# A change to a kernel

A Trainium2 kernel in raw Bass. Each change is traced through the code before it is run; then its result is given, and at the end why.

## The inputs

From the reference program:

~~~python
D_MODEL = 1024
BATCH = 1
SEQ = 256
DEPTH = 4
DEC_BATCH = 8
DEC_SEQ = 16
PAST_LEN = 128
CHUNK = 64
N_META = 16
N_MIXERS = 3
N_A = (DEPTH + N_MIXERS - 1) // N_MIXERS
N_B = (DEPTH + N_MIXERS - 2) // N_MIXERS
N_C = DEPTH // N_MIXERS
N_HEADS = 16
N_KV_HEADS = 4
HEAD_DIM = D_MODEL // N_HEADS
GROUP = N_HEADS // N_KV_HEADS
IDX_HEADS = 8
IDX_DIM = 64
TOP_K_MAX = 256
Q_BLOCK = 128
NEG_INF = -1e30
N_BUCKETS = 32
MAX_DISTANCE = 128
D_RNN = D_MODEL
LRU_BLOCKS = 4
LRU_BLOCK = D_RNN // LRU_BLOCKS
CONV_B = 4
LRU_C = 8.0
CONV_C = 3
D_FF = -(-8 * D_MODEL // (3 * 256)) * 256
RMS_EPS = 1e-6
kernel_name = "hybrid_dsa_rglru_shortconv_stream_step"
~~~

The reference program's inputs, by name, type and shape:

~~~text
x_prompt: float32 [1, 256, 1024]
x_sample: float32 [8, 16, 1024]
cache_k: float32 [2, 8, 128, 4, 64]
cache_v: float32 [2, 8, 128, 4, 64]
cache_kidx: float32 [2, 8, 128, 64]
state_h: float32 [1, 8, 1024]
state_conv_b: float32 [1, 8, 3, 1024]
state_conv_c: float32 [1, 8, 2, 1024]
meta_tokens: float32 [16, 1024]
rel_bias: float32 [32, 16]
norm_mix: float32 [4, 1024]
norm_ffn: float32 [4, 1024]
norm_final: float32 [1024]
a_wq: float32 [2, 1024, 1024]
a_wk: float32 [2, 1024, 256]
a_wv: float32 [2, 1024, 256]
a_wo: float32 [2, 1024, 1024]
a_wiq: float32 [2, 1024, 512]
a_wik: float32 [2, 1024, 64]
a_wiw: float32 [2, 1024, 8]
b_wy: float32 [1, 1024, 1024]
b_by: float32 [1, 1024]
b_wx: float32 [1, 1024, 1024]
b_bx: float32 [1, 1024]
b_conv_w: float32 [1, 4, 1024]
b_conv_b: float32 [1, 1024]
b_wr: float32 [1, 4, 256, 256]
b_br: float32 [1, 1024]
b_wi: float32 [1, 4, 256, 256]
b_bi: float32 [1, 1024]
b_lam: float32 [1, 1024]
b_wo: float32 [1, 1024, 1024]
b_bo: float32 [1, 1024]
c_win: float32 [1, 1024, 3072]
c_conv_w: float32 [1, 3, 1024]
c_wo: float32 [1, 1024, 1024]
f_wg: float32 [4, 1024, 2816]
f_wu: float32 [4, 1024, 2816]
f_wd: float32 [4, 2816, 1024]
~~~

## The kernel

This version passes the check below. Parts that the changes do not touch are left out, as marked.

~~~python
from contextlib import ExitStack
import numpy as np
import concourse.bass as bass
from concourse import mybir
F32 = mybir.dt.float32
F32R = mybir.dt.float32r
BF16 = mybir.dt.bfloat16
ALU = mybir.AluOpType
ACT = mybir.ActivationFunctionType
D = 1024
CH = D // 128
META, SEQ = 16, 256
NP_TOK = META + SEQ
NB, NQ, PAST = 8, 16, 128
# ... lines 15 to 20 left out
CHUNK = 64
EPS = 1e-6
KEYS_S = PAST + NQ
KEYS_A = META + 2 * CHUNK
KEYS_B = NP_TOK
TOPK_P, TOPK_S = 64, 36
ROUNDS_P = TOPK_P // 8
PAD_S = -TOPK_S % 8
# ... lines 29 to 46 left out
    return k, sum(1 for kd, _ in REC[:k] if kd != "g")
# ... lines 48 to 51 left out
C_ID, C_DUP, C_D16, C_BSEL = 0, 128, 256, 272
NCONST = 280
# ... lines 54 to 56 left out
    runs = []
# ... lines 58 to 66 left out
LAYER_OF_A = [0, 3]
U_WO, U_WO_R = 17, 20
def core_groups(a):
    groups = []
    for gp in range(2):
        for t, r0 in ((0, 0), (0, 2), (1, 0), (1, 2)) if gp == 0 else ((0, 0), (1, 0), (0, 2), (1, 2)):
            groups.append([("prompt", gp, (t, gi, r)) for r in (r0, r0 + 1) for gi in range(2)])
        for half in range(2):
            groups.append([("sample", gp, 4 * half + b) for b in range(4)])
        if a == 0:
            groups.append([("meta", gp, 0)])
    return groups
GROUPS = [core_groups(a) for a in range(2)]
ITEMS = [[it for g in GROUPS[a] for it in g] for a in range(2)]
N_IT = [len(i) for i in ITEMS]
IB = [0, N_IT[0]]
# ... lines 83 to 90 stand in the diff
    at, k = [], 0
    for its in GROUPS[a]:
        kind, _, what = its[0]
        for s in range(len(its)):
            if kind == "meta" or (kind == "prompt" and what[0]):
                at.append((k, 0, True))
                k += 1
            else:
                at.append((k, s % 2, s % 2 == 1))
                k += s % 2
    return at, k
USE, N_USE = zip(*[turn_uses(a) for a in range(2)])
UB = [0, N_USE[0]]
# ... lines 104 to 112 stand in the diff
        for its in GROUPS[a]:
            kind, of, what = its[0]
            if of != gp:
                continue
            if kind == "prompt":
                og.append((k + what[0], what[2] == 2))
                k += 2 if what[0] and what[2] else 0
# ... lines 120 to 125 left out
LAG_NORM, LAG_TURN, LAG_COPY, LAG_PV, LAG_HI, LAG_LO = 1, 3, 4, 5, 6, 7
# ... lines 127 to 141 left out
def program(nc, w_all, x_t, params, consts, rel_t, st_b, st_h, st_c, ck_t, cki_t, cv,
            y_t, k_t, v_t, ki_t, h_o, cb_o, cc_o):
    ctx = ExitStack()
    with ctx:
        cursor = [nc.sbuf_base if not callable(nc.sbuf_base) else nc.sbuf_base()]
        cursor[0] = (cursor[0] + 63) // 64 * 64
        def at(name, shape, dt, offset):
            return nc.alloc_sbuf_tensor_at(name, shape, dt, offset=offset)
# ... lines 150 to 152 left out
        def sb(name, shape, dt=F32):
            t = at(name, shape, dt, cursor[0])
            cursor[0] += size(shape, dt)
            return t
        class Region:
            def __init__(self, start, nbytes):
                self.at, self.end = start, start + nbytes
            def sb(self, name, shape, dt=F32):
                t = at(name, shape, dt, self.at)
                self.at += size(shape, dt)
                assert self.at <= self.end, (name, self.at - self.end)
                return t
        def sem(name):
            return ctx.enter_context(nc.semaphore(name))
        x = sb("x", [128, CH, T])
        ra = cursor[0]
        a_hi, a_lo = sb("a_hi", [128, CH, T], F32R), sb("a_lo", [128, CH, T], F32R)
        rb = cursor[0]
        b_hi, b_lo = sb("b_hi", [128, CH, T], F32R), sb("b_lo", [128, CH, T], F32R)
        buf_bytes = cursor[0] - rb
        raw = sb("raw", [128, RING, 1024])
# ... lines 174 to 181 stand in the diff
        cst = sb("cst", [128, NCONST])
        ones = sb("ones", [128, 128])
        ident_b = sb("ident_b", [128, 128], BF16)
# ... lines 185 to 191 left out
        h0a = sb("h0a", [128, CH, NB])
        small = sb("small", [128, 12, CH])
        kiw = sb("kiw", [128, T])
# ... lines 195 to 201 stand in the diff
        rel_row = sb("rel_row", [16, RELW])
        rh = cursor[0]
# ... lines 204 to 211 stand in the diff
        kz = R.sb("kz", [128, 2, 2, NP_TOK])
        k_s = R.sb("k_s", [128, NB, 2, KEYS_S])
        v_tok = R.sb("v_tok", [128, 5, 256])
        v_c = R.sb("v_c", [128, NB, 256])
# ... lines 216 to 224 stand in the diff
        qi_t = R.sb("qi_t", [128, 4, SEQ])
        qi_blk = R.sb("qi_blk", [128, NB, 128])
        kiz = R.sb("kiz", [128, 2, NP_TOK])
        NR = 4
        relu_p = [R.sb(f"relu_p{n}", [128, 2 * KEYS_A]) for n in range(NR)]
        relu_s = [R.sb(f"relu_s{n}", [128, KEYS_S]) for n in range(2)]
        w_blk = R.sb("w_blk", [128, NB, 128])
        w_exp = R.sb("w_exp", [128, 128])
        half_b, pt_bytes = CH * T * 2, 3 * 512 * 4
        assert pt_bytes <= half_b
        full_b = size([128, CH, T], F32)
        pt = [[at("pt00", [128, 3, 512], F32, rb + half_b), at("pt01", [128, 3, 512], F32, rb + full_b + half_b)],
              [at("pt10", [128, 3, 512], F32, ra), at("pt11", [128, 3, 512], F32, ra + pt_bytes)]]
        R = Region(rtemp, 4 * T * 4)
        NL = 5
        lg = [R.sb(f"lg{n}", [128, NP_TOK]) for n in range(NL)]
        nmx = R.sb("nmx", [128, 8])
        esum = R.sb("esum", [128, 8])
        rinv = R.sb("rinv", [128, 8])
        squared = [gate_s, up_s, silu_s, hid_s, sqsum, sq, std, rstd]
        yg = at("yg", [128, CH, T], F32, ra)
        R = Region(rh, hbytes)
# ... lines 247 to 255 left out
        R = Region(rh, hbytes)
# ... lines 257 to 261 left out
        bank = [ctx.enter_context(nc.psum_tensor(f"bank{n}", [128, 512], F32)) for n in range(8)]
# ... lines 263 to 266 left out
        unit_used = sem("unit_used")
# ... lines 268 to 272 left out
        ss_done = sem("ss_done")
        std_ready = sem("std_ready")
        rstd_ready = sem("rstd_ready")
        silu_ready = sem("silu_ready")
        hid_ready = sem("hid_ready")
        hid_hi = sem("hid_hi")
# ... lines 279 to 285 stand in the diff
        set_up = sem("set_up")
        consts_made = sem("consts_made")
        pool_set = sem("pool_set")
# ... lines 289 to 295 left out
        relu_done = sem("relu_done")
        summed = sem("summed")
        wsum_done = sem("wsum_done")
# ... lines 299 to 311 stand in the diff
        rows_set, tap_ready = sem("rows_set"), sem("tap_ready")
        xc_fed = sem("xc_fed")
        gate_out = sem("gate_out")
# ... lines 315 to 325 left out
        def width(item):
            kind, _, what = item
            return (KEYS_A, KEYS_B)[what[0]] if kind == "prompt" else KEYS_S if kind == "sample" else META
        def turned(item):
            kind, _, what = item
            if kind == "prompt":
                return [META, META + 128] if what[0] else [META]
            return [0]
        def dense_bank(a, k):
# ... lines 335 to 344 stand in the diff
            return CH * (n - 1) + m
        def out_bank(t0, m):
            return bank[4 + m] if m < 4 else bank[(t0 + 16 + m) % 4]
        def aff(i, k, c):
            return c if i is None else i * k + c
        C0 = [0, 0, 0, META]
# ... lines 351 to 368 left out
        def out_views(a, g, dst):
            kind, gp, what = GROUPS[a][g][0]
            ps = bank[6 + OUT[a][g][0] % 2]
            rows = [slice(0, 64), slice(64, 128)]
# ... lines 373 to 383 left out
        def backwards(v):
            n = v.shape[-1]
            return bass.AP(v.tensor, offset=v.offset + n - 1, ap=[list(v.ap[0]), [-1, n]])
        block = ctx.enter_context(nc.Block())
        @block.sync
        def _(sp):
            def load(i, u, k):
# ... lines 391 to 393 left out
                src = w_all[u] if i is None else w_all[bass.ds(i * k + u, 1)].rearrange("o p n -> (o p) n")
                sp.dma_start(raw[:, s, :], src).then_inc(raw_in[s], 16)
# ... lines 396 to 401 left out
            for dst, src in ((cst, consts), (stb, st_b), (sth, st_h), (stc, st_c)):
                sp.dma_start(dst[:], src).then_inc(in_small, 16)
# ... lines 404 to 411 left out
            def load_halves(w):
                for n in range(8):
# ... lines 414 to 416 left out
                    src = w_all[m:m + 2, :, c:c + 512].rearrange("o p n -> p o n")
                    sp.dma_start(raw[:, u % RING, :].rearrange("p (o n) -> p o n", o=2), src).then_inc(raw_in[u % RING], 16)
# ... lines 419 to 424 left out
            for m in (0, 4):
                sp.wait_ge(y_ready, m + 2)
                sp.dma_start(y_t[:, m:m + 2, :], yg[:, m:m + 2, META:T]).then_inc(y_out, 16)
            sp.wait_ge(y_out, 16 * 4)
        @block.gpsimd
        def _(pool):
            pool.memset(ones[:], 1.0).then_inc(pool_set, 1)
            pool.memset(eps_c[:], EPS).then_inc(pool_set, 1)
            def zeros_of_scores():
                for v in (w_blk, kiz, qi_blk):
                    pool.memset(v[:], 0.0).then_inc(zeroed, 1)
# ... lines 436 to 450 stand in the diff
                for pr in range(2):
                    pool.dma_start(bias_s[:, pr, :], bass.AP(scratch.tensor, offset=8 * pr * RELW + RELW - 1 - (REL - PAST) - (KEYS_S - 1),
                                   ap=[[RELW, 8], [1, NQ], [1, KEYS_S]])).then_inc(in_bias, 16)
                    pool.dma_start(bias_m[:, pr, :], bass.AP(scratch.tensor, offset=8 * pr * RELW + RELW - 1 - REL - (META - 1),
                                   ap=[[RELW, 8], [1, NQ], [1, META]])).then_inc(in_bias, 16)
                pool.dma_start(v_c[:], cv[a]).then_inc(in_bias, 16)
            def load_keys(a):
                pool.dma_start(ki_s[0:64, :, 0:PAST], cki_t[a]).then_inc(in_cache, 16)
                pool.dma_start(ki_s[64:128, :, 0:PAST], cki_t[a]).then_inc(in_cache, 16)
                for pr in range(2):
                    pool.dma_start(k_s[:, :, pr, 0:PAST], ck_t[a][:, pr]).then_inc(in_cache, 16)
            def squares(n, m, tile):
                if tile is not None:
                    pool.wait_ge(evacuated, tile + 1)
                if m == 0:
                    pool.wait_ge(ss_done, n)
                    pool.tensor_tensor(sqsum[:], x[:, m, :], x[:, m, :], ALU.mult).then_inc(acc_ready, 1)
                else:
                    pool.wait_ge(acc_ready, acc_count(n, m))
                    pool.tensor_tensor(sq[:], x[:, m, :], x[:, m, :], ALU.mult).then_inc(sq_ready, 1)
                    pool.wait_ge(sq_ready, acc_count(n, m) - n + 1)
                    pool.tensor_tensor(sqsum[:], sqsum[:], sq[:], ALU.add).then_inc(acc_ready, 1)
            def histories(rows, first, step_, width, n):
# ... lines 474 to 498 stand in the diff
                pool.wait_ge(in_small, 64)
                pool.tensor_copy(xe[:, :, XC_P:XCW].rearrange("p c (b w) -> p c b w", b=NB)[:, :, :, 0:3], stb[:]).then_inc(rows_set, 1)
                pool.wait_ge(rows_set, 2)
                def tap(m):
# ... lines 503 to 506 left out
                    pool.tensor_scalar(cv1[:, m % 2, 0:n], xe[:, m, 0:n], par[:, P_CW, m:m + 1], par[:, P_CB, m:m + 1],
                                       ALU.mult, ALU.add).then_inc(tap_ready, 1)
# ... lines 509 to 534 left out
            for v in few:
# ... lines 536 to 541 left out
                pool.tensor_copy(rel_row[:, RELW - c - n:RELW - c], rel_sb[:, b:b + 1].to_broadcast([16, n])).then_inc(pool_set, 1)
            pool.wait_ge(pool_set, 4 + len(runs))
            pool.dma_start(scratch, rel_row[:]).then_inc(rel_out, 16)
# ... lines 545 to 551 stand in the diff
                    if a:
                        pool.wait_ge(unit_used, UNIT0[l])
                        zeros_of_scores()
# ... lines 555 to 561 stand in the diff
                    for gi in range(2):
                        rows = slice(64 * gi, 64 * gi + 64)
                        pool.dma_start(k_t[a][rows, :, 0:NP_TOK], kz[rows, gi, :, :]).then_inc(out_sem, 16)
                    for pr in range(2):
# ... lines 566 to 572 stand in the diff
                if l == 2:
                    pool.wait_ge(conv_ready, 3 * CH)
                    pool.tensor_copy(hist_c[:], histories(ce, CC_P, CC_S, 2, 1 + NB)).then_inc(hist, 1)
# ... lines 576 to 584 left out
        def _(pe):
            def unit(i, u, k, blocks, rhs, c0, ps, first, last, fed_from=None, cols=128, done=True, half=None, after=None):
# ... lines 587 to 590 left out
                for n, (b, kc) in enumerate(blocks):
# ... lines 592 to 596 left out
                    mm = pe.matmul(out, wl, hi[:, kc, c0:T], start=False, stop=(last and n == len(blocks) - 1))
                    if done and n == len(blocks) - 1:
                        mm.then_inc(unit_used, 1)
                    elif half is not None and n == len(blocks) - 1:
                        mm.then_inc(half, 1)
# ... lines 602 to 607 left out
            def sum_squares(n):
# ... lines 609 to 612 left out
                pe.matmul(bank[4][:, 0:T], ones[:], sqsum[:], start=True, stop=True).then_inc(ss_done, 1)
# ... lines 614 to 636 left out
            def attention(l, a):
# ... lines 638 to 696 left out
                def values_by_token():
# ... lines 698 to 700 left out
                    for n in range(5):
                        for ch in range(2):
                            col = 256 * (n % 2) + 128 * ch
                            if n < 2:
                                src = v_f[:, ch, META + 128 * n:META + 128 * n + 128]
                            else:
                                src = v_p[:, ch, 4 * (n - 2):4 * (n - 2) + 4, :].rearrange("p b k -> p (b k)")
                            mm = pe.transpose(bank[5 + n // 2][:, col:col + 128], src, ident)
                    mm.then_inc(vt_done, 1)
# ... lines 710 to 717 left out
                def dense(k, b):
# ... lines 719 to 735 left out
                    mm = pe.matmul(out, wl, hi[:, kc, c0:T], start=False, stop=(kc == ends[1]))
                    if b == 7:
                        mm.then_inc(unit_used, 1)
                    elif k >= 4 and b == 3:
                        mm.then_inc(half_done, 1)
                def logits(n):
                    kind, gp, what = ITEMS[a][n]
                    keys = width(ITEMS[a][n])
                    if n < 2:
                        pe.wait_ge(evacuated, t0 + 12 + n)
                    else:
                        pe.wait_ge(lg_ready, IB[a] + n - 1)
# ... lines 748 to 755 stand in the diff
                        pe.wait_ge(evacuated, t0 + 9 + 4 * gp + 4)
                        pe.matmul(ps, sel_b[:, b, :], mask[2][:, 0:KEYS_S], start=True, stop=False)
                        mm = pe.matmul(ps, q_blk[:, gp, b, :], k_s[:, b, gp, :], start=False, stop=True)
                    else:
                        for gi in range(2):
                            mm = pe.matmul(ps, q_blk[:, gp, NB, :], kz[:, gi, gp, 0:META], start=(gi == 0), stop=(gi == 1))
                    mm.then_inc(lg_done, 1)
                def turn(n):
                    k, h, ends = USE[a][n]
                    g, s = GROUP_OF[a][n], slot_of(a, n)
                    if h == 0:
                        if k >= 2:
                            pe.wait_ge(pt_copied, UB[a] + k - 1)
# ... lines 769 to 779 stand in the diff
                        mm = pe.transpose(ps[:, 256:384], few[f % 2][:], ident)
                    if ends:
                        mm.then_inc(tr_done, 1)
                def values(g):
                    kind, gp, what = GROUPS[a][g][0]
# ... lines 785 to 812 stand in the diff
                    mm.then_inc(pv_done, 1)
                for n in range(N_IT[a] + LAG_PV + 1):
                    if n < N_IT[a]:
                        logits(n)
                    for k, b in DENSE[a][n]:
                        dense(k, b)
                    if 0 <= n - LAG_TURN < N_IT[a]:
                        turn(n - LAG_TURN)
                    for g, e in enumerate(LAST[a]):
                        if e + LAG_PV == n:
                            values(g)
                pe.wait_ge(o_ready, OB[a] + N_OUT[a])
                pe.wait_ge(lg_ready, IB[a] + N_IT[a])
# ... lines 826 to 876 left out
            for c in range(3):
                for n, v in enumerate((sqsum, gate_s)):
                    mm = pe.matmul(bank[4][:, 8 * c:8 * c + 8], v[:, META + 128 * c:META + 128 * c + 128], ones[:, 0:8],
# ... lines 880 to 886 left out
        def _(act):
# ... lines 888 to 929 left out
            def ffn(l):
# ... lines 931 to 934 left out
                with act.Fori(0, FCH // 2) as i:
                    for j in range(2):
# ... lines 937 to 941 left out
                        dst = h_hi[:, bass.ds(i * 2 + j, 1), c0:T].rearrange("p o t -> p (o t)")
# ... lines 943 to 946 left out
            def attention(l, a):
# ... lines 948 to 952 left out
                def relu(r):
                    act.wait_ge(sc_done, 20 * a + r + 1)
                    src = bank[6 + r % 2]
                    if r < 12:
# ... lines 957 to 959 left out
                        keys = 2 * KEYS_A if r < 4 else KEYS_B
                        dst = relu_p[s % NR][:, 0:keys]
                    else:
                        b = 8 * a + r - 12
                        if b >= 2:
                            act.wait_ge(wsum_done, b - 1)
                        keys = KEYS_S
                        dst = relu_s[b % 2][:]
                    nc.scalar.activation(dst, src[:, 0:keys], ACT.Relu).then_inc(relu_done, 1)
# ... lines 969 to 977 left out
                def exp(n):
                    keys = width(ITEMS[a][n])
                    act.wait_ge(lg_ready, IB[a] + n + 1)
                    b8 = n % 8
                    nc.scalar.activation(lg[n % NL][:, 0:keys], lg[n % NL][:, 0:keys], ACT.Exp, bias=nmx[:, b8:b8 + 1],
                                         scale=-1.0, accum_out=esum[:, b8:b8 + 1]).then_inc(ex_done, 1)
                def copies(n):
                    k = USE[a][n][0]
                    kind, gp, what = ITEMS[a][n]
                    g, s = GROUP_OF[a][n], slot_of(a, n)
                    p, ps = pt[gp][buffer_of(a, g)], bank[4 + k % 2]
# ... lines 989 to 1004 stand in the diff
                    act.wait_ge(pv_done, GB[a] + g + 1)
                    if g < 2:
                        act.wait_ge(out_sem, 16 * OUTS[l])
                    for src, dst in out_views(a, g, b_hi):
                        ins = nc.scalar.activation(dst, src, ACT.Copy)
                    ins.then_inc(o_hi, 1)
                start = [step_of(a, k, 0) for k in range(8)]
                for n in range(N_IT[a] + LAG_HI):
                    if 0 <= n - LAG_COPY < N_IT[a] and USE[a][n - LAG_COPY][2]:
                        copies(n - LAG_COPY)
                    for g, e in enumerate(LAST[a]):
# ... lines 1016 to 1023 left out
            def recurrent(l):
                u0, t0 = UNIT0[l], TILE0[l]
                c4, nc4 = par2[:, 2, :], par2[:, 3, :]
                def gelu(m):
                    act.wait_ge(evacuated, t0 + rec_unit("y", m)[1] + 1)
                    nc.scalar.activation(y_b[:, m, :], y_b[:, m, :], ACT.Gelu_apprx_tanh, bias=par[:, P_BY, m:m + 1]).then_inc(gelu_ready, 1)
                def biased(m):
                    act.wait_ge(evacuated, t0 + rec_unit("x", m)[1] + 1)
                    for v in (xe[:, m, 3:XC_P], xe[:, m, XC_P:XCW].rearrange("p (b w) -> p b w", b=NB)[:, :, 3:XC_S]):
                        nc.scalar.activation(v, v, ACT.Identity, bias=par[:, P_BX, m:m + 1]).then_inc(xb_ready, 1)
                def high(m):
                    act.wait_ge(conv_ready, m + 1)
                    nc.scalar.activation(b_hi[:, m, :], xc[:, m, :], ACT.Copy).then_inc(conv_hi, 1)
                def gate(w):
                    act.wait_ge(unit_used, u0 + rec_unit("g", w)[0] + 1)
# ... lines 1039 to 1112 left out
        def _(dve):
# ... lines 1114 to 1186 left out
            def attention(l, a):
# ... lines 1188 to 1200 left out
                def indexer_q(j):
# ... lines 1202 to 1205 left out
                    for par_, p in enumerate(rows):
                        c = 64 * par_ + NQ * j
                        ins = nc.vector.tensor_tensor(qi_blk[p, :, c:c + NQ], streams(ps[p, S0:T]), streams(rstd[p, S0:T]), ALU.mult)
# ... lines 1209 to 1212 left out
                for par_, p in enumerate(rows):
                    ins = nc.vector.tensor_copy(kiz[p, par_, :], bank[4][p, 0:NP_TOK])
                ins.then_inc(aux_ready, 1)
                for par_ in range(2):
                    ins = nc.vector.tensor_tensor(
# ... lines 1218 to 1227 left out
                diag = bass.AP(w_blk[:].tensor, offset=w_blk[:].offset, ap=[list(w_blk[:].ap[0]), [128 + NQ, NB], [1, NQ]])
# ... lines 1229 to 1234 left out
                def sums(r):
# ... lines 1236 to 1238 left out
                    keys = (KEYS_A, KEYS_B)[t]
                    w = work[t][:, 0:keys]
                    for n, h in enumerate(heads):
                        src = relu_p[s % NR][:, keys * n:keys * n + keys]
                        if h == 0:
                            ins = nc.vector.tensor_scalar(w, src, w_tok[:, t, 0:1], None, ALU.mult)
                        else:
                            ins = nc.vector.scalar_tensor_tensor(out=w, in0=src, scalar=w_tok[:, t, h:h + 1], in1=w,
# ... lines 1247 to 1249 left out
                    ins.then_inc(summed, 1)
# ... lines 1251 to 1257 left out
                def mask_made(t):
                    nc.vector.tensor_scalar(mask[t][:], work[t][:], TAKEN, MASKED, ALU.not_equal, ALU.mult).then_inc(masks, 1)
                def keys_out(k):
                    ps = done(5 + k)
                    if k == 0:
                        dve.wait_ge(zeroed, ZEROED * a + 4)
# ... lines 1264 to 1270 left out
                def queries(dst, src, r):
                    return nc.vector.scalar_tensor_tensor(out=dst, in0=src, scalar=HD ** -0.5, in1=r, op0=ALU.mult, op1=ALU.mult)
                def queries_out(m, ps):
                    if m == 0:
                        dve.wait_ge(zeroed, ZEROED * a + 5)
                    gp, r = m // 4, m % 4
                    queries(q_t[:, m, :], ps[:, META - c0:S0 - c0], rstd[:, META:S0])
                    for gi, p in enumerate(rows):
                        c = 64 * gi + NQ * r
                        if not c0:
                            queries(q_blk[p, gp, NB, c:c + NQ], ps[p, 0:META], rstd[p, 0:META])
                        ins = queries(q_blk[p, gp, 0:NB, c:c + NQ], streams(ps[p, S0 - c0:T - c0]), streams(rstd[p, S0:T]))
                    ins.then_inc(evacuated, 1)
                def values_out():
                    dve.wait_ge(vt_done, a + 1)
                    nc.vector.tensor_copy(v_tok[:, 0:2, :].rearrange("p t c -> p (t c)"), bank[5][:])
# ... lines 1287 to 1293 stand in the diff
                                          .to_broadcast([128, 2, 4, META])).then_inc(v_spread, 1)
                split(None, 0, u0 + 5 + AHEAD)
                for r in range(8):
# ... lines 1297 to 1323 left out
                for _ in range(2):
                    take(1)
                dve.wait_ge(wsum_done, NB * (a + 1))
                chain(nc.vector.memset(work[2][:, KEYS_S:KEYS_S + PAD_S], DUMMY))
                nc.vector.tensor_copy(work[2][:, 0:KEYS_S], bank[4][:, 0:KEYS_S]).then_inc(scores_copied, 1)
# ... lines 1329 to 1331 left out
                queries_out(2, done(11))
                for _ in range(2):
                    take(1)
# ... lines 1335 to 1384 stand in the diff
                        ins = nc.vector.tensor_tensor(dst, src, hi.bitcast(F32), ALU.subtract)
                    ins.then_inc(o_ready, 1)
                def half_out(m):
                    if m % 2:
                        dve.wait_ge(unit_used, u0 + 17 + m // 2 + 1)
                    else:
                        dve.wait_ge(half_done, 4 * a + m // 2 + 1)
                    xm = x[:, m, c0:T]
                    nc.vector.tensor_tensor(xm, dense_bank(a, 4 + m)[:, 0:T - c0], xm, ALU.add).then_inc(evacuated, 1)
# ... lines 1394 to 1410 stand in the diff
                        if ends[k] + 1 == n:
                            if k < 4:
                                dve.wait_ge(unit_used, u0 + 13 + k + 1)
# ... lines 1414 to 1416 left out
                    for g, e in enumerate(LAST[a]):
                        if e + LAG_LO == n < N_IT[a] + LAG_LO - 1 and OUT[a][g][1]:
                            low(g)
                    for k in range(8):
                        if start[k] + 1 == n:
                            split(None, 0, u0 + 13 + k + AHEAD)
                    if n == 2:
                        take(1)
                    if n == 3:
                        mask_made(1)
                    if n in (4, 6, 8, 10, 12):
                        take(2)
# ... lines 1429 to 1432 left out
            def recurrent(l):
                u0, t0 = UNIT0[l], TILE0[l]
                rows = lambda v: v.rearrange("p (b w) -> p b w", b=NB)
                def copy_out(k, kind, m):
                    if kind == "g":
                        return
                    dve.wait_ge(unit_used, u0 + k + 1)
# ... lines 1440 to 1446 left out
                def taps(m):
# ... lines 1448 to 1456 left out
                    nc.vector.scalar_tensor_tensor(out=rows(xc[:, m, S0:T]), in0=rows(xe[:, m, XC_P:XCW])[:, :, 3:XC_S], scalar=cw(3),
                                                   in1=rows(cv[:, XC_P:XCW])[:, :, 0:NQ], op0=ALU.mult, op1=ALU.add).then_inc(conv_ready, 1)
                def rest(m):
                    dve.wait_ge(th_ready, m + 1)
                    dve.wait_ge(decays, 2 * m + 1)
                    nc.vector.scalar_tensor_tensor(out=qq[:, m, :], in0=qq[:, m, :], scalar=1.0, in1=th[:, m, :],
                                                   op0=ALU.add, op1=ALU.mult).then_inc(q_ready, 1)
# ... lines 1464 to 1649 left out
    ins = {
        "w_all": _units(a),
        "x_t": _chunks(tokens).transpose(0, 2, 1),
        "params": _chunks(params),
        "consts": consts,
        "rel_t": a["rel_bias"].T,
# ... lines 1656 to 1662 left out
    ins = {k: np.ascontiguousarray(v) for k, v in ins.items()}
# ... lines 1664 to 1685 left out
~~~

## The check

Each version is built for the chip and then run in the instruction-level simulator with its race detector on. The run must end, and the outputs must be finite and agree with the reference within bounds. A version can fail by a data race, a semaphore race, a deadlock, NaN or inf, wrong values, a read of memory that it has not written, or a refusal by the build. The simulator fills memory that was never written with NaN and refuses most reads of bytes that still belong to an earlier tile.

## Change 1, to the kernel above

~~~diff
--- before.py
+++ after.py
@@ -83,8 +83,6 @@
 GROUP_OF = [[g for g, its in enumerate(GROUPS[a]) for _ in its] for a in range(2)]
 LAST = [[max(n for n, h in enumerate(GROUP_OF[a]) if h == g) for g in range(len(GROUPS[a]))] for a in range(2)]
 GB = [0, len(GROUPS[0])]
-PROMPT = [[n for n, it in enumerate(ITEMS[a]) if it[0] == "prompt"] for a in range(2)]
-PB = [0, len(PROMPT[0])]
 def buffer_of(a, g):
     return (g - len(GROUPS[a]) // 2 * GROUPS[a][g][0][1]) % 2
 def turn_uses(a):
@@ -104,9 +102,13 @@
 def slot_of(a, n):
     g = GROUP_OF[a][n]
     return n - (LAST[a][g] - len(GROUPS[a][g]) + 1)
-SLOT_COL = (0, 256, 128, 384)
+def fours(a, g):
+    return sum(len(its) == 4 for its in GROUPS[a][:g])
 def fourth(a, k):
     return [g for g, its in enumerate(GROUPS[a]) if len(its) == 4][k]
+FB = [0, fours(0, len(GROUPS[0]))]
+SLOT_COL = (0, 256, 128, 384)
+KR = META
 def out_groups(a):
     og, k = [], 0
     for gp in range(2):
@@ -174,8 +176,7 @@
         w_hi, w_lo = sb("w_hi", [128, RING, 1024], F32R), sb("w_lo", [128, RING, 1024], F32R)
         rtemp = cursor[0]
         gate_s, up_s, silu_s, hid_s = (sb(n, [128, T]) for n in ("gate_s", "up_s", "silu_s", "hid_s"))
-        rsq = cursor[0]
-        v_p = at("v_p", [128, 2, 12, 32], F32, rsq)
+        v_p = at("v_p", [128, 2, 12, 32], F32, cursor[0])
         sq, sqsum, std, rstd = (sb(n, [128, T]) for n in ("sq", "sqsum", "std", "rstd"))
         par = sb("par", [128, NPAR, CH])
         par2 = sb("par2", [128, 5, CH])
@@ -195,7 +196,6 @@
         mask = [sb("mask_a", [128, KEYS_A], BF16), sb("mask_b", [128, KEYS_B], BF16),
                 sb("mask_s", [128, KEYS_S + PAD_S], BF16)]
         fin = sb("fin", [128, 8])
-        few = [sb(f"few{n}", [128, 128]) for n in range(2)]
         top8 = sb("top8", [128, 3, 8])
         w_tok = sb("w_tok", [128, 3, IH])
         rel_sb = sb("rel_sb", [16, 32])
@@ -204,8 +204,7 @@
         h_hi, h_lo = sb("h_hi", [128, FCH, T], F32R), sb("h_lo", [128, FCH, T], F32R)
         hbytes = cursor[0] - rh
         ident = cst[:, C_ID:C_ID + 128]
-        bm = [at("bm0", [128, NP_TOK], F32, rsq), at("bm1", [128, NP_TOK], F32, rsq + 1088), sb("bm2", [128, NP_TOK])]
-        diag = [at(f"diag{n}", [128, 128], F32, rsq + 2176 + 512 * n) for n in range(4)]
+        few = [sb(f"few{n}", [128, 128]) for n in range(2)]
         R = Region(rh, hbytes)
         q_t = R.sb("q_t", [128, CH, SEQ])
         q_blk = R.sb("q_blk", [128, 2, NB + 1, 128])
@@ -216,9 +215,7 @@
         bias_p = R.sb("bias_p", [128, HEADS, NP_TOK])
         bias_s = R.sb("bias_s", [128, 2, KEYS_S])
         bias_m = R.sb("bias_m", [128, 2, META])
-        rk = R.at
         ki_s = R.sb("ki_s", [128, NB, KEYS_S])
-        few_t = [at(f"few_t{n}", [128, 512], F32, rk + 2048 * n) for n in range(2)]
         work = [R.sb("work_a", [128, KEYS_A]), R.sb("work_b", [128, KEYS_B]), R.sb("work_s", [128, KEYS_S + PAD_S])]
         R = Region(rb, buf_bytes)
         v_f = R.sb("v_f", [128, 2, T])
@@ -279,7 +276,7 @@
         in_x = [sem(f"in_x{n}") for n in range(CH // 2)]
         in_par, in_small, in_rel, in_cache = sem("in_par"), sem("in_small"), sem("in_rel"), sem("in_cache")
         in_bias = sem("in_bias")
-        zeroed, ZEROED = sem("zeroed"), 7 + NL
+        zeroed, ZEROED = sem("zeroed"), 5 + NL
         scores_copied = sem("scores_copied")
         half_done = sem("half_done")
         first_done = sem("first_done")
@@ -299,13 +296,11 @@
         masks = sem("masks")
         vt_done, vt_ready = sem("vt_done"), sem("vt_ready")
         lg_done, lg_ready = sem("lg_done"), sem("lg_ready")
-        ex_done, diag_ready = sem("ex_done"), sem("diag_ready")
-        rinv_ready, biased_ready = sem("rinv_ready"), sem("biased_ready")
+        ex_done, pn_ready = sem("ex_done"), sem("pn_ready")
         tr_done = sem("tr_done")
         pt_copied = sem("pt_copied")
         pv_done = sem("pv_done")
-        few_ready, few_copied = sem("few_ready"), sem("few_copied")
-        v_spread = sem("v_spread")
+        few_ready, v_spread, rinv_ready = sem("few_ready"), sem("v_spread"), sem("rinv_ready")
         o_hi, o_ready = sem("o_hi"), sem("o_ready")
         conv_ready, conv_hi = sem("conv_ready"), sem("conv_hi")
         gelu_ready, xb_ready = sem("gelu_ready"), sem("xb_ready")
@@ -335,10 +330,12 @@
             return bank[(TILE0[LAYER_OF_A[a]] + 13 + k % 2) % 4]
         def logit_bank(a, n):
             return bank[(TILE0[LAYER_OF_A[a]] + 15 + n % 2) % 4]
-        GROUPS4 = [sum(len(its) == 4 for its in GROUPS[a]) for a in range(2)]
-        FB = [0, GROUPS4[0]]
-        def fours(a, g):
-            return sum(len(its) == 4 for its in GROUPS[a][:g])
+        def few_upto(a, n):
+            return 4 * FB[a] + sum(ITEMS[a][i][0] != "meta" for i in range(n + 1))
+        def few_turned(a, g):
+            kind, gp, what = GROUPS[a][g][0]
+            t = pt[gp][buffer_of(a, g)]
+            return t[:, 2, 384:512] if kind == "prompt" and what[0] else t[:, 1, 128:256]
         def uses_upto(a, g):
             return UB[a] + USE[a][LAST[a][g]][0] + 1
         def acc_count(n, m):
@@ -436,15 +433,6 @@
             def zeros_of_core():
                 for v in (kz[:], q_blk[:]):
                     pool.memset(v, 0.0).then_inc(zeroed, 1)
-            def zeros_of_rows(a):
-                for v in lg:
-                    pool.memset(v[:], 0.0).then_inc(zeroed, 1)
-                pool.wait_ge(ss_done, 2 * LAYER_OF_A[a] + 1)
-                pool.memset(v_p[:], 0.0).then_inc(zeroed, 1)
-            def zeros_of_turned(a):
-                pool.wait_ge(wsum_done, NB * (a + 1))
-                pool.memset(few_t[0][:], 0.0)
-                pool.memset(few_t[1][:], 0.0).then_inc(zeroed, 1)
             def load_core(a):
                 pool.dma_start(bias_p[:], bass.AP(scratch.tensor, offset=RELW - 1 - (REL - META - 128) - (NP_TOK - 1),
                                                   ap=[[1, 128], [RELW, HEADS], [1, NP_TOK]])).then_inc(in_bias, 16)
@@ -474,25 +462,19 @@
                 v = rows[:, :, first - width:first]
                 return bass.AP(v.tensor, offset=v.offset, ap=[list(v.ap[0]), list(v.ap[1]), [step_, n], [1, width]])
             def rows_of_core(a):
-                pool.wait_ge(in_bias, 96 * (a + 1))
-                pool.wait_ge(vt_done, a + 1)
-                def biased(j):
-                    _, gp, (t, gi, r) = ITEMS[a][PROMPT[a][j]]
-                    keys = width(ITEMS[a][PROMPT[a][j]])
-                    pool.wait_ge(masks, 3 * a + 1 + t)
-                    if j >= 3:
-                        pool.wait_ge(lg_ready, IB[a] + PROMPT[a][j - 3] + 1)
-                    pool.tensor_tensor(bm[j % 3][:, 0:keys], backwards(bias_p[:, 4 * (2 * gp + gi) + r, 0:keys]), mask[t][:, 0:keys],
-                                       ALU.add).then_inc(biased_ready, 1)
-                j = 0
+                def few_keys(n):
+                    kind, gp, _ = ITEMS[a][n]
+                    if kind == "meta":
+                        return
+                    f, s = fours(a, GROUP_OF[a][n]), slot_of(a, n)
+                    if f >= 2:
+                        pool.wait_ge(tr_done, UB[a] + USE[a][LAST[a][fourth(a, f - 2)]][0] + 1)
+                    pool.wait_ge(rinv_ready, IB[a] + n + 1)
+                    c = 0 if kind == "prompt" else PAST
+                    pool.tensor_scalar(few[f % 2][:, 32 * s:32 * s + 16], lg[n % NL][:, c:c + 16], rinv[:, n % 8:n % 8 + 1], None,
+                                       ALU.mult).then_inc(few_ready, 1)
                 for n in range(N_IT[a]):
-                    while j < len(PROMPT[a]) and PROMPT[a][j] <= n + 2:
-                        biased(j)
-                        j += 1
-                    pool.wait_ge(rinv_ready, IB[a] + n + 1)
-                    if n >= 4:
-                        pool.wait_ge(tr_done, UB[a] + USE[a][n - 4][0] + 1)
-                    pool.tensor_scalar(diag[n % 4][:], ident, rinv[:, n % 8:n % 8 + 1], None, ALU.mult).then_inc(diag_ready, 1)
+                    few_keys(n)
             def recurrent(l):
                 pool.wait_ge(unit_used, UNIT0[l])
                 pool.memset(xe[:, :, 0:3], 0.0).then_inc(rows_set, 1)
@@ -545,7 +527,8 @@
             pool.wait_ge(rel_out, 16)
             load_core(0)
             pool.wait_ge(ss_done, 1)
-            zeros_of_rows(0)
+            for v in lg:
+                pool.memset(v[:], 0.0).then_inc(zeroed, 1)
             for l in range(DEPTH):
                 if l in LAYER_OF_A:
                     a = LAYER_OF_A.index(l)
@@ -555,7 +538,8 @@
                         load_keys(a)
                         zeros_of_core()
                         load_core(a)
-                        zeros_of_rows(a)
+                        for v in lg:
+                            pool.memset(v[:], 0.0).then_inc(zeroed, 1)
                     pool.wait_ge(aux_ready, 3 * a + 1)
                     pool.dma_start(ki_t[a], kiw[0:64, :]).then_inc(out_sem, 16)
                     pool.wait_ge(evacuated, TILE0[l] + 9)
@@ -566,7 +550,6 @@
                         pool.dma_start(k_t[a][:, pr, NP_TOK:T].rearrange("p (b q) -> p b q", b=NB),
                                        k_s[:, :, pr, PAST:KEYS_S]).then_inc(out_sem, 16)
                     pool.dma_start(v_t[a], v_f[:]).then_inc(out_sem, 16)
-                    zeros_of_turned(a)
                     rows_of_core(a)
                 if l == 1:
                     recurrent(l)
@@ -748,8 +731,10 @@
                     ps = logit_bank(a, n)[:, 0:keys]
                     if kind == "prompt":
                         t, gi, r = what
+                        pe.wait_ge(masks, 3 * a + 1 + t)
                         pe.wait_ge(evacuated, t0 + 9 + 4 * gp + r + 1)
-                        mm = pe.matmul(ps, q_t[:, 4 * gp + r, 128 * t:128 * t + 128], kz[:, gi, gp, 0:keys], start=True, stop=True)
+                        pe.matmul(ps, ident_b[:], mask[t][:, 0:keys], start=True, stop=False)
+                        mm = pe.matmul(ps, q_t[:, 4 * gp + r, 128 * t:128 * t + 128], kz[:, gi, gp, 0:keys], start=False, stop=True)
                     elif kind == "sample":
                         b = what
                         pe.wait_ge(masks, 3 * a + 3)
@@ -769,11 +754,10 @@
                         else:
                             pe.wait_ge(scores_copied, a + 1)
                             pe.wait_ge(vt_ready, a + 1)
-                    pe.wait_ge(diag_ready, IB[a] + n + 1)
+                    pe.wait_ge(pn_ready, IB[a] + n + 1)
                     ps = bank[4 + k % 2]
                     for i, c in enumerate(turned(ITEMS[a][n])):
-                        mm = pe.matmul(ps[:, 128 * (h + i):128 * (h + i) + 128], lg[n % NL][:, c:c + 128], diag[n % 4][:],
-                                       start=True, stop=True)
+                        mm = pe.transpose(ps[:, 128 * (h + i):128 * (h + i) + 128], lg[n % NL][:, c:c + 128], ident)
                     if s == 3:
                         f = fours(a, g)
                         pe.wait_ge(few_ready, 4 * FB[a] + 4 * f + 4)
@@ -785,28 +769,32 @@
                     p = pt[gp][buffer_of(a, g)]
                     og, ends = OUT[a][g]
                     pe.wait_ge(pt_copied, uses_upto(a, g))
-                    if len(GROUPS[a][g]) == 4:
-                        pe.wait_ge(few_copied, FB[a] + fours(a, g) + 1)
                     if og >= 2:
                         pe.wait_ge(o_ready, OB[a] + og - 1)
                     ps = bank[6 + og % 2]
                     if kind == "prompt":
-                        tiles = [0, 1, 2] if what[0] else [0, 2]
                         col = 128 * what[2]
-                        for i in tiles:
+                        for i in range(2 if what[0] else 1):
                             for gi in range(2):
                                 v = 64 * (2 * gp + gi)
-                                src = p[:, i, 256 * gi:256 * gi + 256] if i < 2 else few_t[g % 2][:, 256 * gi:256 * gi + 256]
-                                mm = pe.matmul(ps[64 * gi:64 * gi + 64, col:col + 256], v_tok[:, i, v:v + 64], src,
-                                               start=(i == 0), stop=(i == 2))
+                                pe.matmul(ps[64 * gi:64 * gi + 64, col:col + 256], v_tok[:, i, v:v + 64],
+                                          p[:, i, 256 * gi:256 * gi + 256], start=(i == 0), stop=False)
+                        for s in range(4):
+                            gi, c = s % 2, col + 128 * (s // 2)
+                            v = 64 * (2 * gp + gi)
+                            rows = slice(32 * s, 32 * s + KR)
+                            mm = pe.matmul(ps[64 * gi:64 * gi + 64, c:c + 128], v_tok[rows, 2, v:v + 64], few_turned(a, g)[rows, :],
+                                           start=False, stop=True)
                     elif kind == "sample":
                         pe.wait_ge(in_bias, 96 * (a + 1))
                         for n, (_, _, b) in enumerate(GROUPS[a][g]):
                             cols = slice(SLOT_COL[n], SLOT_COL[n] + 128)
-                            v = slice(128 * gp, 128 * gp + 128)
-                            if n == 0:
-                                pe.matmul(ps[:], v_tok[:, 3 + b // 4, v], few_t[g % 2][:], start=True, stop=False)
-                            mm = pe.matmul(ps[:, cols], v_c[:, b, v], p[:, 0, cols], start=False, stop=(n == 3))
+                            pe.matmul(ps[:, cols], v_c[:, b, 128 * gp:128 * gp + 128], p[:, 0, cols], start=True, stop=False)
+                        for n, (_, _, b) in enumerate(GROUPS[a][g]):
+                            cols = slice(SLOT_COL[n], SLOT_COL[n] + 128)
+                            rows = slice(32 * n, 32 * n + KR)
+                            mm = pe.matmul(ps[:, cols], v_tok[rows, 3 + b // 4, 128 * gp:128 * gp + 128], few_turned(a, g)[rows, :],
+                                           start=False, stop=True)
                     else:
                         mm = pe.matmul(ps[:, 0:128], v_tok[0:META, 2, 128 * gp:128 * gp + 128], p[0:META, 0, 0:128],
                                        start=True, stop=True)
@@ -989,16 +977,15 @@
                     act.wait_ge(tr_done, UB[a] + k + 1)
                     if g >= 2:
                         act.wait_ge(pv_done, GB[a] + g - 1)
+                    if gp and buffer_of(a, g):
+                        act.wait_ge(unit_used, u0 + 17)
+                    tiles = 3 if s == 3 else 2
+                    src = ps[:, 0:128 * tiles].rearrange("p (i q) -> p i q", i=tiles)
                     if kind == "prompt" and what[0]:
-                        tiles = 3 if s == 3 else 2
-                        c = SLOT_COL[s]
-                        nc.scalar.activation(p[:, 0:tiles, c:c + 128], ps[:, 0:128 * tiles].rearrange("p (i q) -> p i q", i=tiles),
-                                             ACT.Copy).then_inc(pt_copied, 1)
+                        nc.scalar.activation(p[:, 0:tiles, SLOT_COL[s]:SLOT_COL[s] + 128], src, ACT.Copy).then_inc(pt_copied, 1)
                     elif kind != "meta":
-                        tiles = 3 if s == 3 else 2
-                        dst = p[:, 0:2, :].rearrange("p i (c q) -> p (i c) q", q=256)[:, 0:tiles, 128 * (s // 2):128 * (s // 2) + 128]
-                        nc.scalar.activation(dst, ps[:, 0:128 * tiles].rearrange("p (i q) -> p i q", i=tiles),
-                                             ACT.Copy).then_inc(pt_copied, 1)
+                        halves = p[:, 0:2, :].rearrange("p i (c q) -> p (i c) q", q=256)
+                        nc.scalar.activation(halves[:, 0:tiles, 128 * (s // 2):128 * (s // 2) + 128], src, ACT.Copy).then_inc(pt_copied, 1)
                     else:
                         nc.scalar.activation(p[0:META, 0, 0:128], ps[0:META, 0:128], ACT.Copy).then_inc(pt_copied, 1)
                 def high(g):
@@ -1287,7 +1274,6 @@
                     nc.vector.tensor_copy(v_tok[:, 2:4, :].rearrange("p t c -> p (t c)"), bank[6][:])
                     nc.vector.tensor_copy(v_tok[:, 4, :], bank[7][:, 0:256]).then_inc(vt_ready, 1)
                 def spread():
-                    dve.wait_ge(zeroed, ZEROED * a + 6 + NL)
                     dve.wait_ge(evacuated, t0 + 9)
                     nc.vector.tensor_copy(v_p[:, :, 4:12, 0:NQ], v_f[:, :, S0:T].rearrange("p c (b q) -> p c b q", b=NB)).then_inc(v_spread, 1)
                     nc.vector.tensor_copy(v_p[:, :, 0:4, 0:META], v_f[:, :, 0:META].rearrange("p c (o q) -> p c o q", o=1)
@@ -1335,50 +1321,31 @@
                 queries_out(3, done(12))
                 dve.wait_ge(scores_copied, a + 1)
                 dve.wait_ge(in_bias, 96 * (a + 1))
-                dve.wait_ge(zeroed, ZEROED * a + 6 + NL)
+                dve.wait_ge(zeroed, ZEROED * (a + 1))
                 def reduced(n):
                     kind, gp, what = ITEMS[a][n]
                     keys = width(ITEMS[a][n])
                     dve.wait_ge(lg_done, IB[a] + n + 1)
                     if n >= NL:
                         dve.wait_ge(tr_done, UB[a] + USE[a][n - NL][0] + 1)
+                        dve.wait_ge(few_ready, few_upto(a, n - NL))
                     if kind == "prompt":
                         t, gi, r = what
-                        j = PROMPT[a].index(n)
-                        dve.wait_ge(biased_ready, PB[a] + j + 1)
-                        bias = bm[j % 3][:, 0:keys]
+                        bias = bias_p[:, 4 * (2 * gp + gi) + r, 0:keys]
                     elif kind == "sample":
-                        bias = backwards(bias_s[:, gp, :])
+                        bias = bias_s[:, gp, :]
                     else:
-                        bias = backwards(bias_m[:, gp, :])
-                    nc.vector.tensor_tensor_reduce(lg[n % NL][:, 0:keys], logit_bank(a, n)[:, 0:keys], bias, -1.0, 3.0e38,
+                        bias = bias_m[:, gp, :]
+                    nc.vector.tensor_tensor_reduce(lg[n % NL][:, 0:keys], logit_bank(a, n)[:, 0:keys], backwards(bias), -1.0, 3.0e38,
                                                    ALU.add, ALU.min, nmx[:, n % 8:n % 8 + 1]).then_inc(lg_ready, 1)
-                def inverse(n):
+                def normalise(n):
+                    kind, gp, what = ITEMS[a][n]
                     dve.wait_ge(ex_done, IB[a] + n + 1)
-                    nc.vector.reciprocal(rinv[:, n % 8:n % 8 + 1], esum[:, n % 8:n % 8 + 1]).then_inc(rinv_ready, 1)
-                def few_keys(n):
-                    kind, gp, _ = ITEMS[a][n]
-                    if kind == "meta":
-                        return
-                    f, s = fours(a, GROUP_OF[a][n]), slot_of(a, n)
-                    if f >= 2:
-                        dve.wait_ge(tr_done, UB[a] + USE[a][LAST[a][fourth(a, f - 2)]][0] + 1)
+                    b8 = n % 8
+                    nc.vector.reciprocal(rinv[:, b8:b8 + 1], esum[:, b8:b8 + 1]).then_inc(rinv_ready, 1)
                     dve.wait_ge(rinv_ready, IB[a] + n + 1)
-                    c = 0 if kind == "prompt" else PAST
-                    nc.vector.tensor_scalar(few[f % 2][:, 32 * s:32 * s + 16], lg[n % NL][:, c:c + 16], rinv[:, n % 8:n % 8 + 1], None,
-                                            ALU.mult).then_inc(few_ready, 1)
-                def few_out(g):
-                    kind, gp, what = GROUPS[a][g][0]
-                    p = pt[gp][buffer_of(a, g)]
-                    turned = p[:, 2, 384:512] if kind == "prompt" and what[0] else p[:, 1, 128:256]
-                    dve.wait_ge(pt_copied, uses_upto(a, g))
-                    if g >= 2:
-                        dve.wait_ge(pv_done, GB[a] + g - 1)
-                    dve.wait_ge(zeroed, ZEROED * (a + 1))
-                    for s in range(4):
-                        at_s = slice(32 * s, 32 * s + 32)
-                        ins = nc.vector.tensor_copy(few_t[g % 2][at_s, SLOT_COL[s]:SLOT_COL[s] + 128], turned[at_s, :])
-                    ins.then_inc(few_copied, 1)
+                    row = lg[n % NL][:, META:width(ITEMS[a][n])] if kind == "prompt" else lg[n % NL][:, 0:PAST]
+                    nc.vector.tensor_scalar(row, row, rinv[:, b8:b8 + 1], None, ALU.mult).then_inc(pn_ready, 1)
                 def low(g):
                     dve.wait_ge(o_hi, OB[a] + OUT[a][g][0] + 1)
                     for (src, dst), (_, hi) in zip(out_views(a, g, b_lo), out_views(a, g, b_hi)):
@@ -1394,17 +1361,12 @@
                 start = [step_of(a, k, 0) for k in range(8)]
                 ends = [step_of(a, k, 7) for k in range(4)] + [step_of(a, 4 + m // 2, 4 * (m % 2) + 3) for m in range(8)]
                 for n in range(N_IT[a] + LAG_LO):
-                    for g, e in enumerate(LAST[a]):
-                        if e + LAG_PV == n and len(GROUPS[a][g]) == 4:
-                            few_out(g)
                     if n < N_IT[a]:
                         reduced(n)
-                    if 0 <= n - 2 < N_IT[a]:
-                        few_keys(n - 2)
                     if n == 0:
                         split(None, 0, u0 + 12 + AHEAD)
                     if 0 <= n - LAG_NORM < N_IT[a]:
-                        inverse(n - LAG_NORM)
+                        normalise(n - LAG_NORM)
                     if n == N_IT[a] + LAG_LO - 1:
                         low(len(LAST[a]) - 1)
                     for k in range(12):
~~~

### Trace

**Step 1. Hunks in order.**
- `PROMPT` and `PB` go; `fours`, `FB` and `KR = META` (16) come.
- `rsq`, `bm`, `diag` and `few_t` go; `v_p` keeps its address; `few` moves after `h_lo`.
- `ZEROED` drops from 7+NL to 5+NL; `diag_ready`, `biased_ready` and `few_copied` go; `pn_ready` comes.
- `few_upto` and `few_turned` are added.
- Pool: the memsets of `v_p` and `few_t` and the bias+mask adds go. Pool now writes `few`.
- PE: the mask enters by an `ident_b` matmul, turns use `ident`, and `values` uses 16-row matmuls on `v_tok` and `few_turned`, in banks 6/7.
- ACT: a `unit_used` wait in `copies`.
- DVE: `reduced` reads `bias_p` directly, `normalise` replaces `inverse`, and `few_out` and one wait in `spread` go.

**Step 2. Space and `few`.** Before, `few` took 1024 bytes and `bm2` 272*4 = 1088. After, only the 1024 stay, so space shrinks. The gap columns of `few` need an earlier write; `for v in few:` is in the Pool setup, body left out, and `pool_set, 4 + len(runs)` fits two memsets there beside those of `ones` and `eps_c`.

**Step 3. `v_p` without its memset.** It spans 2*12*32*4 = 3072 bytes over `sq` and `sqsum` (T = 400, 1600 bytes each). Both are written in full before the layer's attention (by `squares` only ahead of layer 3's), so the transposes read finite bytes. Could `spread` write while PE still reads `sqsum`? `dve.wait_ge(evacuated, t0 + 9)` follows evacuations that use `rstd`, which derives from the `ss_done` matmul. Rows 16 to 31 of each 32-row block come out as junk; the consumers take `slice(32 * s, 32 * s + KR)`, 16 rows, so the junk is never multiplied.

**Step 4. `zeroed` counts.** Scores give 3, core 2, `lg` NL = 5: 10 = 5+NL. `queries_out` waits for `ZEROED * a + 5`, and the main loop for `ZEROED * (a + 1)`. Both agree with the increments.

**Step 5. Mask on PE.** Items 0 to 7 are t=0 and wait for `masks` 3a+1. Item 8 is the first t=1 item and waits for 3a+2. DVE issues `mask_made(1)` at n=3, after `reduced(3)`, well before it needs logits 8. No cycle. `ident_b` is bf16, as is `mask`, and the following fp32 matmul joins the same PSUM group as the sample branch already does. The write of `ident_b` is left out and cannot be judged.

**Step 6. `lg` slots and the counter `few_ready`.** `normalise` scales columns 16 on for prompts, while Pool reads 0:16. For samples it scales 0:128 and Pool reads 128:144. These are disjoint. At n=5 `reduced` waits for `tr_done` 1 and `few_ready` = `few_upto(0, 0)` = 1, so slot 0 is released by both readers. At n=13 it needs `few_upto(8)` = 9. Pool's item 8 (f=2) waits for the `tr_done` of item 7, use 3, hence 4. PE issues turn 7 at n=10 after logits 10, which need `lg_ready` 9, reached at `reduced(8)`. That progresses. For the meta item, columns 16:128 hold old finite values, and only `p[0:META, 0, 0:128]` is copied. For a=1, `4 * FB[1]` carries the total of the first layer.

**Step 7. `rinv` by eights.** Pool's read of `rinv` for item n precedes its `few_ready`. DVE rewrites that column in `normalise(n + 8)`, after `reduced(n + 9)` has waited for `few_upto(n + 4)`. DVE's own read after `reciprocal` is held by `dve.wait_ge(rinv_ready, ...)`.

**Step 8. Turned few keys.** At s=3 of t=1 the third block lands in `p[:, 2, 384:512]`; at s=3 otherwise in `p[:, 1, 128:256]`. Both match `few_turned`. `values` waits for `pt_copied` up to the group's last use, so removing `few_copied` leaves no gap.

**Step 9. Prompt `values`.** Do its start flags harm each other? For i=0, gi=0 writes partitions 0–63 and gi=1 partitions 64–127, each with `start=True`. The Trainium skill's PSUM page says the clear covers the 2 KiB bank on the quadrants written, so the two do not touch each other. All later matmuls, the four 16-row ones included, have `start=False`. The group sharing the bank at column 256 starts when this one is complete; its clear leaves data alone. The sums are right.

**Step 10. Row tiles.** The 16-row matmuls start at partitions 0, 32, 64 and 96, legal row positions. s=0 and s=2 write partitions 0–63 of one bank from different row tiles. The PSUM page names this a collision on hardware. Whether the simulator models it for two instructions of PE is not stated, so this stays only possible.

**Step 11. Sample `values`, group 4 (a=0, items 16–19).** `ps` is a whole bank [128, 512]. The first loop issues four matmuls, each `start=True, stop=False`:
- n=0 writes columns 0:128 and sets their bits.
- n=1 writes 256:384 with `start=True`: the bits of the whole bank on all four quadrants are cleared, then 256:384 are set.
- n=2 does the same, leaving only 128:256 set.
- n=3 leaves only 384:512 set.

The second loop runs with `start=False, stop=True`. n=0 finds the bits of 0:128 clear, so it overwrites the partial sum over the 128 cached keys with the product of the 16 new keys. n=1 and n=2 do likewise at 256:384 and 128:256. Only n=3 accumulates.

Could separate columns protect them? No: the zero region is the bank, not the columns. The removed code had one `start=True` at `n == 0` over `ps[:]` and `start=False` on every `v_c` matmul, so this hazard is new.

**Step 12. Size of the damage.** In every sample group three of four streams lose `v_c` times their probabilities, in both attention layers and both `gp`. The probabilities were normalised over all 144 keys, so the result is finite and far too small. It passes through `out_views` to the output projection and `y_t`, and onward to later layers' states.

**Step 13. ACT wait.** `unit_used >= u0 + 17` guards `pt11`, which lies over `a_hi`. gp=1 logits wait for evacuations up to t0+17, whose dense units 13 to 16 are issued before them. No hang appears.

**Step 14. Weighing.** The bit clear in step 11 follows from program order on one engine and holds on every schedule. The row-tile collision is only possible in this check. Nothing found makes NaN, a cycle or a stale read. The forecast is finite, wrong values in the sample streams.

Verdict before the run: it gives wrong values (chance of passing: 7 in 100).

### Result

The version failed with a data race.

~~~text
PsumBankConflict: PSUM bank conflict (core 0): PE WRITE(bank6) and the earlier PE WRITE(bank6) both use PSUM bank 6, partitions 0-31, and nothing orders them: the earlier instruction is PE instruction #435 and engine PE is only synchronized with PE instructions through #420. PSUM collision: two Tensor Engine matmuls from different row tiles (stationary operands at SBUF partitions 0 and 64, tiling mode 32x64) write the same PSUM bank quadrant (partitions 0-63 and 0-63) without ordering. The PE array runs different row tiles of one tiling mode concurrently; on trn2 this is NRT error 1004 (PSUM_COLLISION) at 4 or more fp32 columns per matmul and silently wrong sums at 1-2 columns.
Prior Instruction I-1736 :  PE Matmult out=[dt.float32@bank6_set:[[512, 64], [1, 128]]] in=[dt.float32@pt00_119_set+640:[[1536, 16], [1, 128]], dt.float32@v_tok_98_set+512:[[1280, 16], [1, 64]]] start_tensor_calc=False stop_tensor_calc=True tile_size=(32, 64) tile_position=(0, 0) 
Current Instruction I-1738 :  PE Matmult out=[dt.float32@bank6_set+128:[[512, 64], [1, 128]]] in=[dt.float32@pt00_119_set+98944:[[1536, 16], [1, 128]], dt.float32@v_tok_98_set+82432:[[1280, 16], [1, 64]]] start_tensor_calc=False stop_tensor_calc=True tile_size=(32, 64) tile_position=(64, 0) 
~~~

## Trying a fix

Step 10 found it: I-1736 is `s` = 0 (SBUF partition 0), I-1738 `s` = 2 (partition 64), both on partitions 0-63 of bank6. The sample branch repeats it. These row tiles get completion waits on PE; step 11's start flags need each stream finished before the next start.

~~~diff
--- before.py
+++ after.py
@@ -302,4 +302,5 @@
         pv_done = sem("pv_done")
         few_ready, v_spread, rinv_ready = sem("few_ready"), sem("v_spread"), sem("rinv_ready")
+        few_added = sem("few_added")
         o_hi, o_ready = sem("o_hi"), sem("o_ready")
         conv_ready, conv_hi = sem("conv_ready"), sem("conv_hi")
@@ -784,16 +785,22 @@
                             v = 64 * (2 * gp + gi)
                             rows = slice(32 * s, 32 * s + KR)
+                            if s:
+                                pe.wait_ge(few_added, 3 * (FB[a] + fours(a, g)) + s)
                             mm = pe.matmul(ps[64 * gi:64 * gi + 64, c:c + 128], v_tok[rows, 2, v:v + 64], few_turned(a, g)[rows, :],
                                            start=False, stop=True)
+                            if s < 3:
+                                mm.then_inc(few_added, 1)
                     elif kind == "sample":
                         pe.wait_ge(in_bias, 96 * (a + 1))
                         for n, (_, _, b) in enumerate(GROUPS[a][g]):
                             cols = slice(SLOT_COL[n], SLOT_COL[n] + 128)
+                            if n:
+                                pe.wait_ge(few_added, 3 * (FB[a] + fours(a, g)) + n)
                             pe.matmul(ps[:, cols], v_c[:, b, 128 * gp:128 * gp + 128], p[:, 0, cols], start=True, stop=False)
-                        for n, (_, _, b) in enumerate(GROUPS[a][g]):
-                            cols = slice(SLOT_COL[n], SLOT_COL[n] + 128)
                             rows = slice(32 * n, 32 * n + KR)
                             mm = pe.matmul(ps[:, cols], v_tok[rows, 3 + b // 4, 128 * gp:128 * gp + 128], few_turned(a, g)[rows, :],
                                            start=False, stop=True)
+                            if n < 3:
+                                mm.then_inc(few_added, 1)
                     else:
                         mm = pe.matmul(ps[:, 0:128], v_tok[0:META, 2, 128 * gp:128 * gp + 128], p[0:META, 0, 0:128],
~~~

Each 16-row matmul now waits for its predecessor in the group; groups sharing a bank are already ordered through `pt_copied`. Every group of four adds three counts, matching `3 * (FB[a] + fours(a, g))`, and the last matmul keeps `pv_done`. Sample streams are complete before another start clears the bits, so none loses its cached part. One semaphore is added where three had gone. The left-out fills of `few` and a hidden later fault remain the risk. Chance of passing: 84 in 100.

The patched version stopped with an error in the simulator.

~~~text
RuntimeError: I-1740: start=False matmul into bank6 outside an open accumulation group in that PSUM bank (none started, already stopped, or the data belongs to another group): missing start=True?
~~~

### A second try, on top of the first

The collision is gone; the first patch kept a second fault that it had hidden. The message refuses I-1740, a `start=False` matmul into bank6. The earlier message had `s` = 0 and `s` = 2 at I-1736 and I-1738; with the two added waits in between, I-1740 is likely `s` = 2. The matmuls over `col:col + 256` open one group per `gi`, hence per half of the partitions. `s` = 0 carries `stop=True` and closes the group of partitions 0-63, so `s` = 2 at `col + 128` finds it stopped; `s` = 1 and `s` = 3 stand so on the other half. The stop flag belongs to the last matmul of each half, `s` = 2 and `s` = 3. In the sample branch every stop is already followed by a fresh start.

~~~diff
--- before.py
+++ after.py
@@ -788,5 +788,5 @@
                                 pe.wait_ge(few_added, 3 * (FB[a] + fours(a, g)) + s)
                             mm = pe.matmul(ps[64 * gi:64 * gi + 64, c:c + 128], v_tok[rows, 2, v:v + 64], few_turned(a, g)[rows, :],
-                                           start=False, stop=True)
+                                           start=False, stop=(s >= 2))
                             if s < 3:
                                 mm.then_inc(few_added, 1)
~~~

Each half of the partitions now opens with its wide matmul and closes with its last 16-row one, the pattern the old `stop=(i == 2)` had per `gi`. Sums do not change, since the stop flag leaves the written-bits alone. The waits and their counts stay. Sample streams open and close one after another in a bank. What is left is a fault later in the run that the two stops hid, perhaps in the left-out fills of `few`. Chance of passing: 87 in 100.

The patched version passed the check.

The run confirms the two patches together; the patched version was not run on a chip. They cure the collision but order more than needed: `s` = 1, `s` = 2 and `s` = 3 each also wait for a neighbour on other quadrants, which the collision rule does not ask. No run tested the sample hunk alone. That the start flags "need each stream finished" is too strong: by the PSUM page, one `start=True` at `n` = 0 would also do.

## Why change 1 failed

Queue order on PE does not order different row tiles of one tiling mode. By the message and the Trainium skill's PSUM page, two of them in one tiling mode may not write one bank quadrant unordered, even in disjoint columns. The chip would be harmed: that page gives error 1004 at four or more columns, and here there are 128.

The second fault breaks a rule of the simulator: as the second message puts it, these `start=False` matmuls need a group still open there; the page finds no such rule on the chip. The page finds no effect of `last_mm` on hardware, so the second patch only satisfies the simulator; the first patch cures what a chip would meet.

Before the change, full-height `few_t[g % 2]` operands and `stop=(i == 2)` kept both rules.

The trace in hindsight. Step 10 found the very pair, s=0 and s=2 on partitions 0–63, then left it as "only possible" because the simulator's modelling was "not stated". The check names a race detector, and the PSUM page gives the collision as measured between two TensorE writes. The printed loop has no wait between s=0 and s=2. Group 0 is a prompt group, so it runs before any sample group; step 14 should have ranked it first.

Step 9 looked at the start flags alone. It passed over `stop=True` on all four 16-row matmuls, which closes each half's group at s=0 and s=1; the second run was refused for that.

Step 11 missed that its second loop has the same row-tile fault: `rows = slice(32 * n, 32 * n + KR)` with outputs on all partitions of one bank. Its own finding, four `start=True` in one bank before the sums are complete, follows from the PSUM page's clear rule, but no run showed it; the patched version finishes each stream before the next start.

Step 6 is also wrong: Pool's item 8 has f=2, so `fourth(a, f - 2)` is group 0, last item 3, use 1, `tr_done` 2, not item 7 and 4. Progress still holds.

To carry over. When a change slices a matmul's contraction rows at 32-partition offsets, list the row tile, output bank, output quadrants and start and stop flags of each matmul. Writes from two row tiles of one tiling mode to one bank quadrant with no ordering between them are a fault on trn2, even in disjoint columns and from the same engine. In this simulator, where matmuls on different columns of one bank and the same partitions join one group, as here, only the last of them all may carry the stop.
